# A change to a kernel

A Trainium2 kernel in raw Bass. Each change is traced through the code before it is run; then its result is given, and at the end why.

## The inputs

From the reference program:

~~~python
D_MODEL = 1024
BATCH = 1
SEQ = 512
DEPTH = 2
N_A_LAYERS = DEPTH // 2
N_B_LAYERS = DEPTH - N_A_LAYERS
HEAD_DIM = 64
MIX_WIDTH = D_MODEL
MEM_HEADS = 4
MEM_WIDTH = MEM_HEADS * HEAD_DIM
MAIN_WIDTH = MIX_WIDTH - MEM_WIDTH
CHUNK = 128
A_GROUPS = 6
A_GROUP_DIM = MAIN_WIDTH // A_GROUPS
FOX_HEADS = MAIN_WIDTH // HEAD_DIM
Q_BLOCK = 128
N_MEM = 256
D_FF = -(-8 * D_MODEL // (3 * 256)) * 256
RMS_EPS = 1e-6
LN_EPS = 1e-5
FORGET_BIAS = 4.0
DEPTH_2 = 1
GRID_W = 64
CTX_LEN = 256
RWKV_WIDTH = 512
RWKV_HEAD = 64
RWKV_HEADS = RWKV_WIDTH // RWKV_HEAD
DECAY_LORA = 32
AAA_LORA = 32
GATE_LORA = 96
DIFF_WIDTH = D_MODEL - RWKV_WIDTH
DIFF_HEAD = 64
DIFF_HEADS = DIFF_WIDTH // (2 * DIFF_HEAD)
D_FF_2 = 2816
CONV_W = 3
ROPE_THETA = 10000.0
NORM_EPS = 1e-6
LN_X_EPS = 64e-5
SUBLN_EPS = 1e-5
ATTN_SCALE = DIFF_HEAD ** -0.5
RWKV_COLS = 3 * RWKV_WIDTH + DECAY_LORA + AAA_LORA + GATE_LORA
DIFF_QK = DIFF_HEADS * 2 * DIFF_HEAD
DIFF_V = DIFF_HEADS * 2 * DIFF_HEAD
def setup_inputs(seed=0):
    out = dict(first_inputs(seed))
    for name, value in second_inputs(seed + 1).items():
        if name != "x":
            out[name + "_2"] = value
    return out
def setup_inputs(seed=0):
    import zlib
    import numpy as np
    out = dict(_drawn_inputs(seed))
    spreads = {}
    factors = {'ln_mem': 5.145,
     'ln_v_b': 5.96,
     'b_forget': 28.248,
     'b_mod_2': 3.492,
     'g_pre_mix_2': 6.924,
     'g_post_mix_2': 8.0,
     'g_pre_ffn_2': 5.818,
     'g_post_ffn_2': 8.0,
     'w2_fwd_2': 43.373,
     'a0_fwd_2': 8.0,
     'a2_fwd_2': 5.32,
     'w2_bwd_2': 41.506,
     'a0_bwd_2': 8.0,
     'a2_bwd_2': 5.351,
     'k_a_2': 2.724,
     'r_k_2': 3.559,
     'ln_x_w_2': 200.0,
     'ln_x_b_2': 200.0,
     'lam_q1_2': 8.0,
     'lam_k1_2': 8.0,
     'lam_q2_2': 39.027,
     'lam_k2_2': 8.0,
     'subln_w_2': 200.0,
     'ffn_conv_b_2': 8.0,
     'ln_shared': 5.384,
     'c_ctx_2': 2.803,
     'w0_fwd_2': 6.923,
     'w0_bwd_2': 6.378,
     'k_k_2': 44.321}
    for name, (base, spread) in spreads.items():
        noise = np.random.default_rng([zlib.crc32(name.encode()), seed]).standard_normal(out[name].shape)
        drawn = base * np.exp(spread * noise) if base else spread * noise
        out[name] = jnp.asarray(drawn.astype(out[name].dtype))
    for name, factor in factors.items():
        out[name] = (out[name] * factor).astype(out[name].dtype)
    return out
~~~

## The kernel

This version passes the check below. Parts that the changes do not touch are left out, as marked.

~~~python
from contextlib import ExitStack
import numpy as np
import concourse.bass as bass
from concourse import mybir
F32 = mybir.dt.float32
ALU = mybir.AluOpType
ACT = mybir.ActivationFunctionType
AX_X = mybir.AxisListType.X
P = 128
D = 1024
KD = D // P
S = 512
NM = 256
NC_CTX = 256
D_FF = 2816
KF = D_FF // P
# ... lines 17 to 48 left out
class Chain:
    def __init__(self, eng, sem):
        self.eng, self.sem, self.count, self.per, self.i, self.k = eng, sem, 0, 0, None, 0
    def link(self, ins):
        ins.then_inc(self.sem, 1)
        if self.i is None:
            self.count += 1
            self.eng.wait_ge(self.sem, self.count)
        else:
            self.k += 1
            self.eng.wait_ge(self.sem, self.i * self.per + (self.count + self.k))
    def enter(self, i, per):
        self.i, self.per, self.k = i, per, 0
    def leave(self, trips):
        assert self.k == self.per, (self.k, self.per)
        self.count += trips * self.per
        self.i = None
# ... lines 66 to 129 left out
        mm = pe.transpose(bank[:, j * P:(j + 1) * P], b, k.ident)
# ... lines 131 to 160 left out
    def scalar(k, act):
        load_rows(k, act, 1)
        load_root_table(k, act)
        for c in range(KD):
            pre_square_scalar(k, act, norm, c)
        root_scalar(k, act, norm)
# ... lines 167 to 177 left out
        self.before, k.outs = k.outs, k.outs + KD * len(outs)
        self.nth, k.norms = k.norms, k.norms + 1
        s = k.norm_sems
        self.squared, self.added, self.summed, self.inverted, self.rooted, self.normed = (s[x] for x in NORM_SIGNALS)
# ... lines 182 to 198 left out
def norm_tensor(k, pe, j, bank):
    pe.wait_ge(j.added, KD * (j.nth + 1))
    pe.matmul(bank[:, :j.n], k.means, j.acc, start=True, stop=True).then_inc(j.summed, 1)
# ... lines 202 to 221 left out
        mm = pe.matmul(out[r, :], k.means[:, 0:32], sq[:, t * P:(t + 1) * P], start=start, stop=stop)
# ... lines 223 to 225 left out
        mm = pe.matmul(out[:, t * P:(t + 1) * P], k.ident[:, 32 * t:32 * t + 1].broadcast_to([P, P]), root, start=True, stop=True)
# ... lines 227 to 241 left out
        self.nth, k.posts = k.posts, k.posts + 1
        s = k.post_sems
        self.squared, self.added, self.summed, self.rooted, self.inverted, self.spread, self.scaled, self.moved, self.renewed = (
            s[x] for x in POST_SIGNALS)
# ... lines 246 to 250 left out
def post_add_vector(k, dve, j, n):
# ... lines 252 to 254 left out
    dve.wait_ge(j.added, (KD - 3) * j.nth + n - 1)
    dve.tensor_tensor(j.acc, j.acc, j.sq[:, (n - 1) % 2, :], ALU.add).then_inc(j.added, 1)
def post_sum_tensor(k, pe, j):
    pe.wait_ge(j.added, (KD - 3) * (j.nth + 1))
# ... lines 259 to 261 left out
        mm = column_sums(k, pe, j.sums, j.sq[:, (n - 1) % 2, :], False, n == KD - 1)
    mm.then_inc(j.summed, 1)
def root_scalar(k, act, j):
    act.wait_ge(j.summed, j.nth + 1)
    act.activation(j.root, j.sums, ACT.Sqrt, bias=k.eps).then_inc(j.rooted, 1)
def invert_vector(k, dve, j):
    dve.wait_ge(j.rooted, j.nth + 1)
    dve.reciprocal(j.root, j.root).then_inc(j.inverted, 1)
def spread_tensor(k, pe, j):
    pe.wait_ge(j.inverted, j.nth + 1)
    spread_columns(k, pe, j.rstd, j.root).then_inc(j.spread, 1)
def update_vector(k, dve, j):
    own = k.bank[TMP_BANK]
    dve.wait_ge(j.spread, j.nth + 1)
    for what, c in UPDATE_ORDER:
# ... lines 277 to 292 left out
        else:
            n = 2 * (len(VECTOR_CHUNKS) * j.nth + VECTOR_CHUNKS.index(c))
            dve.wait_ge(j.renewed, n + 1)
            dve.tensor_tensor(k.H[:, c, :], k.H[:, c, :], own, ALU.add).then_inc(j.renewed, 1)
def update_pool(k, pool, j):
    for n, c in enumerate(POOL_CHUNKS):
        pool.wait_ge(j.scaled, len(POOL_CHUNKS) * j.nth + n + 1)
        pool.tensor_tensor(k.H[:, c, :], k.H[:, c, :], j.tmp[:, n % 3, :], ALU.add).then_inc(j.moved, 1)
def wait_updated(eng, j, c):
    if c in POOL_CHUNKS:
        eng.wait_ge(j.moved, len(POOL_CHUNKS) * j.nth + POOL_CHUNKS.index(c) + 1)
    else:
        eng.wait_ge(j.renewed, 2 * (len(VECTOR_CHUNKS) * j.nth + VECTOR_CHUNKS.index(c)) + 2)
SQUARES = 6
class PreNorm:
    def __init__(self, k, src, outs, scratch, post=None):
        self.src, self.outs, self.post = src, outs, post
        self.sq, self.root = view(k.M, scratch, SQUARES, S), view(k.M, scratch + SQUARES * S, P)
        self.sums, self.rstd = k.bank[SUM_BANK][:, P:2 * P], k.bank[PRE_BANK]
        self.before, k.outs = k.outs, k.outs + KD * len(outs)
        self.nth, k.pres = k.pres, k.pres + 1
# ... lines 314 to 317 left out
def pre_square_scalar(k, act, j, c):
    if j.post:
        wait_updated(act, j.post, c)
    else:
        act.wait_ge(k.turn_read, c + 1)
# ... lines 323 to 328 left out
        mm = column_sums(k, pe, j.sums, j.sq[:, c % SQUARES, :], c == 0, c == KD - 1)
# ... lines 330 to 337 left out
def shift_scalar(k, act, j):
    for gain, dst, shift in j.outs:
        if shift is None:
            continue
# ... lines 342 to 344 left out
class Phase:
    soft = False
    first_scalar = None
    def __init__(self, name, sync=None, tensor=None, vector=None, scalar=None, pool=None):
        self.name, self.sync, self.tensor, self.vector, self.scalar, self.pool = name, sync, tensor, vector, scalar, pool
    def steps(self, engine):
        step = {"sync": self.sync, "tensor": self.tensor, "vector": self.vector, "scalar": self.scalar, "pool": self.pool}[engine]
        return step if isinstance(step, list) else [step] if step else []
    def done(self, engine):
        return [step for step in self.steps(engine) if step]
def block_feature(pe, bank, w, c0, m, rhs, kc, k0=0, start=True, stop=True):
    for q in range(kc):
        mm = pe.matmul(bank, w[:, q, c0:c0 + m], rhs(k0 + q), start=start and q == 0, stop=stop and q == kc - 1)
    return mm
def settle(k, pe, phase):
    for other, s in k.phase_end.items():
        if other != "tensor":
            pe.wait_ge(s, k.phase_index[phase] + 1)
class Lead:
# ... lines 364 to 375 stand in the diff
    return mm
def build(nc, a, out, stop=None, consts=None):
    k = Kit()
    k.a = a
    with ExitStack() as ctx:
        k.M = ctx.enter_context(nc.sbuf_tensor("sbuf", [P, WORDS], F32))
        k.psum = ctx.enter_context(nc.psum_tensor("psum", [P, 8 * 512], F32))
        k.bank = [k.psum[:, 512 * i:512 * (i + 1)] for i in range(8)]
        names = []
        def sem(name):
            names.append(name)
            return ctx.enter_context(nc.semaphore(name))
        k.sem = sem
        M = k.M
        k.ident = M[:, O_CST:O_CST + P]
# ... lines 391 to 393 left out
        k.H = view(M, O_H, KD, S)
        k.memT = view(M, O_MEM, KD, NM)
        k.ctxT = view(M, O_CTX, KD, NC_CTX)
        k.slot = lambda n, kc, cols: view(M, O_RING + n * SLOT_WORDS, kc, cols)
# ... lines 398 to 404 stand in the diff
        k.pre_sems = {s: sem(f"pre_{s}") for s in PRE_SIGNALS}
        k.pres, k.shifts = 0, 0
# ... lines 407 to 410 left out
        k.up, k.down = {x: sem(f"up_{x}") for x in UP_SIGNALS}, {x: sem(f"down_{x}") for x in DOWN_SIGNALS}
        k.phase_end = {e: sem(f"phase_end_{e}") for e in ("tensor", "vector", "scalar", "pool")}
        k.row_sources = {}
        for t, rows in enumerate(ROWS):
            r = 0
            for name, n in rows:
# ... lines 417 to 421 left out
                elif name.startswith("rwkv_tap"):
                    src = a["rwkv_conv_2"][0, int(name[-1]), 0:12 * P].rearrange("(c p) -> c p", p=P)
                elif name.startswith("ffn_tap"):
                    src = a["ffn_conv_2"][0, int(name[-1])].rearrange("(c p) -> c p", p=P)
                elif name == "rwkv_wl_taps":
# ... lines 427 to 430 left out
                k.row_sources[name] = (t, r, n, 0, w, src)
                r += n
# ... lines 433 to 441 stand in the diff
            for other, s in k.phase_end.items():
                if other != me and not (me == "tensor" and phases[n].soft):
                    eng.wait_ge(s, n + 1)
        @block.sync
        def _(sp):
            k.sp_stream = Stream(k, sp)
            for ph in phases:
                for step in ph.done("sync"):
                    step(k, sp)
        @block.tensor
        def _(pe):
            k.pe_stream = Stream(k, pe)
            for n, ph in enumerate(phases):
# ... lines 455 to 457 left out
        @block.vector
        def _(dve):
            k.dve = Chain(dve, k.dve_steps)
            for n, ph in enumerate(phases):
# ... lines 462 to 464 left out
        @block.scalar
        def _(act):
            k.act = Chain(act, k.act_steps)
            for n, ph in enumerate(phases):
                for step in ph.done("scalar"):
                    step(k, act)
# ... lines 471 to 477 stand in the diff
                boundary(pool, "pool", n)
A_A = O_ARENA
A_B = A_A + KD * S
A_MIX = A_B + KD * S
A_Y = A_MIX + KD * S
# ... lines 483 to 487 left out
A_MN = A_HID
# ... lines 489 to 502 left out
def norm_phase(k, name, pre, post, fills=None):
# ... lines 504 to 517 left out
    def scalar(k, act):
        root_scalar(k, act, post)
        if not pre:
            return
        for c in range(KD):
            pre_square_scalar(k, act, pre, c)
            if fills and fills.scalar and c == KD - 3:
                fills.scalar(k, act)
        root_scalar(k, act, pre)
        shift_scalar(k, act, pre)
# ... lines 528 to 535 left out
    def pool(k, pool):
        update_pool(k, pool, post)
    return Phase(name, sync=fills.sync if fills else None, tensor=tensor, scalar=scalar, vector=vector, pool=pool)
def joined(first, second):
    def both(name):
        a, b = (p.done(name) for p in (first, second))
        return (lambda k, eng: [step(k, eng) for step in a + b]) if a + b else None
    return Phase(second.name, **{name: both(name) for name in ("sync", "tensor", "vector", "scalar", "pool")})
# ... lines 544 to 547 left out
def mem_projection(k, L):
    t0 = k.plan
    k.plan += 2
    MN, KM, VM = view(k.M, A_MN, KD, NM) if L == 0 else k.memT, view(k.M, A_KM, 2, NM), view(k.M, A_VM, 2, NM)
# ... lines 552 to 574 left out
    return Phase(phase.name, sync=each("sync", other.done("sync") + phase.done("sync")), tensor=steps,
                 vector=each("vector", phase.done("vector") + other.done("vector")),
                 scalar=each("scalar", phase.done("scalar") + other.done("scalar")), pool=phase.pool)
# ... lines 578 to 580 left out
def input_projection_a(k, aside, lead):
# ... lines 582 to 584 left out
    A, U, V, QM = view(M, A_A, KD, S), view(M, A_B, 6, S), view(M, A_V, 4, MAIN), view(M, A_QM, 2, S)
# ... lines 586 to 612 left out
    def tensor(k, pe):
        for h in range(4):
            if h % 2 == 0:
                wt = k.pe_stream.take(KD, 256)
# ... lines 617 to 660 left out
    def scalar(k, act):
        def gelu(u, dst):
            seven.wait_added(act, u, "c12")
            act.activation(dst, dst, ACT.Gelu_apprx_tanh)
        for h in range(4):
            if h == 2:
                for c in range(KD):
                    act.wait_ge(k.turn_read, KD + 1 + c // 2 + 1)
                    norm_square_scalar(k, act, aside, c)
            act.wait_ge(k.half_done, 2 * t0 + h + 1)
            act.activation(U[:, h, :], k.bank[h], ACT.Gelu_apprx_tanh).then_inc(read, 1)
        for u in range(len(units)):
            seven.copy(act, u)
            if u == 1:
                norm_root_scalar(k, act, aside)
                gelu(0, U[:, 4:6, :])
            elif 2 <= u <= 4:
                gelu(u - 1, V[:, :, (u - 2) * 256:(u - 1) * 256])
# ... lines 679 to 682 left out
    turned, st = k.sem("ws_turned"), k.sem("v_stats")
# ... lines 684 to 711 left out
    def scalar(k, act):
        act.wait_ge(st, 1)
        act.activation(mv[:, :, 1:2], mv[:, :, 1:2], ACT.Sqrt).then_inc(rooted, 1)
# ... lines 715 to 740 left out
def attention_output(k, L, w, post):
# ... lines 742 to 745 left out
    scored, maxed, raised, _, turned, copied, halved, valued, inverted, spread, spread_read, taken = (
        k.attention[x] for x in ATTENTION_SIGNALS)
# ... lines 748 to 766 left out
    NEGC, MIX, Y = view(M, A_NEGC, S), view(M, A_MIX, KD, S), view(M, A_Y, KD, S)
    PT, PTM, PR, SP = view(M, A_PT, 2, 8, S), view(M, A_PT, 2, 4, S), view(M, A_PR, 4, S), view(M, A_SP, 2, S)
# ... lines 769 to 771 left out
    bank_of = lambda b: k.bank[b if b < 6 else b - 6]
# ... lines 773 to 853 left out
    def tensor(k, pe):
        tiles = {}
        def block(b, q):
            if q == 0 and b % 2 == 0:
                tiles[b // 2] = k.pe_stream.take(KD, 256)
            if q == 0 and b >= 6:
                pe.wait_ge(read, r0 + b - 5)
            if b == 0 and (q >= 6 or fox):
                pe.wait_ge(taken, by_pair(q - 6 + fox if q >= 6 else q))
            mm = pe.matmul(bank_of(b), tiles[b // 2][:, q, (b % 2) * P:(b % 2) * P + P], MIX[:, q, :], start=q == 0, stop=q == KD - 1)
            if q == KD - 1:
                mm.then_inc(k.half_done, 1)
        early = iter([(b, q) for q in range(6) for b in range(4)])
# ... lines 867 to 995 left out
class Seven:
# ... lines 997 to 999 left out
        self.product, self.sum, self.copied, self.added, self.inputs = (k.seven[x] for x in SEVEN_SIGNALS)
# ... lines 1001 to 1007 left out
    def wait_tile(self, eng, u):
        n = self.t0 + self.units[u].tile
        eng.wait_ge(self.k.tile_landed[n % SLOTS], 16 * (n // SLOTS + 1))
# ... lines 1011 to 1017 left out
    def wait_added(self, eng, u, c):
        eng.wait_ge(self.added, len(ADDS) * (self.base + u) + ADDS.index(c) + 1)
    def wait_copied(self, eng, u):
        eng.wait_ge(self.copied, self.base + u + 1)
    def bank(self, p):
        return self.k.bank[SEVEN_ORDER.index(p)][:, 0:N2]
    def multiply(self, pe, u, p):
# ... lines 1025 to 1049 left out
        else:
            mm.then_inc(self.product, 1)
    def copy(self, act, u):
# ... lines 1053 to 1055 left out
        act.activation(self.CP[:, 0, :], self.bank(1), ACT.Copy).then_inc(self.copied, 1)
# ... lines 1057 to 1064 left out
    def weight_sums(self, dve, u):
        A11, A12, A21, A22 = self.quarters(u)
        self.wait_tile(dve, u)
        if u >= 2:
            self.wait_product(dve, u - 2, 5)
        dve.tensor_tensor(self.sums(u, 1), A21, A22, ALU.add).then_inc(self.sum, 1)
        self.wait_sum(dve, u, 1)
        dve.tensor_tensor(self.sums(u, 2), self.sums(u, 1), A11, ALU.subtract).then_inc(self.sum, 1)
        dve.tensor_tensor(A21, A11, A21, ALU.subtract).then_inc(self.sum, 1)
# ... lines 1074 to 1078 left out
    def add(self, dve, u, c):
# ... lines 1080 to 1090 left out
        dve.tensor_tensor(out, base, flat(self.bank(p)), ALU.add).then_inc(self.added, 1)
class Unit:
    def __init__(self, tile, x, turned, inputs, out, by_token=False):
        self.tile, self.inputs, self.out, self.by_token = tile, inputs, out, by_token
        self.x = (x[:, 0:4, 0:N2], x[:, 0:4, N2:S], x[:, 4:8, 0:N2], x[:, 4:8, N2:S])
        self.turned = [turned[:, n, :, :] for n in range(4)]
def input_projection_b(k, lead):
# ... lines 1098 to 1100 left out
    A, B = view(M, A_A, KD, S), view(M, A_B, KD, S)
# ... lines 1102 to 1113 left out
    units = [Unit(2, B, TB, first + 1, feature(K, 4))]
    units += [Unit(3 + c, B, TB, first + 1, token(c), True) for c in range(3)]
# ... lines 1116 to 1124 left out
        sp.dma_start(NEGC[64:76, :], NEGC[0:12, :]).then_inc(k.bf_in, 16)
    def tensor(k, pe):
        for h in range(4):
# ... lines 1128 to 1135 stand in the diff
                if u == 0 and SEVEN_ORDER.index(p) < 4:
                    pe.wait_ge(read, SEVEN_ORDER.index(p) + 1)
                seven.multiply(pe, u, p)
            k.pe_stream.n += 1
            if u == FORGET:
                wt = k.pe_stream.take(KD, 12)
                block_feature(pe, k.bank[7][0:12, :], wt, 0, 12, lambda q: B[:, q, :], KD).then_inc(k.half_done, 2)
    def scalar(k, act):
        for h in range(4):
            act.wait_ge(k.half_done, 2 * t0 + h + 1)
            act.activation(K[:, h, :], k.bank[h], ACT.Copy).then_inc(read, 1)
        for u in range(len(units)):
            seven.copy(act, u)
            if u == FORGET + 1:
                act.wait_ge(k.half_done, 2 * (t0 + 7))
                act.activation(Z, k.bank[7][0:12, :], ACT.Copy).then_inc(read, 1)
            if u == FORGET + 2:
                act.wait_ge(logged, 1)
                k.act.link(act.activation(E, E, ACT.Exp, scale=-1.0))
                act.activation(E, E, ACT.Ln, bias=1.0).then_inc(logged, 1)
        act.activation(k.M[0:1, O_SML + 205:O_SML + 206], k.eps[0:1, :], ACT.Exp)
    def vector(k, dve):
        seven.input_sums(dve, 0)
        seven.weight_sums(dve, 0)
# ... lines 1160 to 1195 left out
UNITS = KF // 2
UP_ORDER = [(p, t) for p in (1, 2, 6, 5, 7, 4, 3) for t in range(2)][:-1]
UP_SUMS = [(1, 0), (2, 0), (1, 1), (2, 1), (3, 0), (3, 1), (4, 0), (4, 1)]
ADDS = ("c11", "u2", "v2", "u3", "c22", "c21", "c12")
# ... lines 1200 to 1208 left out
def hidden_quarters(k, pairs=slice(0, UNITS)):
    HID = view(k.M, A_HID, UNITS, 2, S)[:, pairs]
    TH = [view(k.M, o, UNITS, N2)[:, pairs] for o in F_TH if o is not None]
    return (HID[:, :, 0, 0:N2], HID[:, :, 0, N2:S], HID[:, :, 1, 0:N2], HID[:, :, 1, N2:S]), TH
def ffn_up(k, name, nth, w1, w2, c1, c2, lead, conv=None, aside=None):
# ... lines 1214 to 1216 left out
    A, HID = view(M, A_A, KD, S), view(M, A_HID, KF, S)
# ... lines 1218 to 1222 left out
    B = (A[:, 0:4, 0:N2], A[:, 0:4, N2:S], A[:, 4:8, 0:N2], A[:, 4:8, N2:S])
# ... lines 1224 to 1226 left out
    bank_of = lambda u, p, t: k.bank[running(u, p, t) % 8][:, 0:N2]
    def nth_of(order, u, *what):
        return (nth * UNITS + u) * len(order) + order.index(what) + 1
    product = lambda u, p, t: nth_of(UP_ORDER, u, p, t)
    summed = lambda u, i, t: nth_of(UP_SUMS, u, i, t)
    copied = lambda u, t: 2 * (nth * UNITS + u) + t + 1
    added = lambda u, c, t: 2 * (len(ADDS) * (nth * UNITS + u) + ADDS.index(c)) + t + 1
    conv_unit = lambda u, n: 4 * u + n
    gated = lambda u, n: 2 * (UNITS * nth + u) + n
    def tile(u, t):
        return k.slot((t0 + 2 * u + t) % SLOTS, KD, 256)
# ... lines 1238 to 1242 left out
    def wait_tile(eng, u, t):
        n = t0 + 2 * u + t
        eng.wait_ge(k.tile_landed[n % SLOTS], 16 * (n // SLOTS + 1))
# ... lines 1246 to 1292 left out
    def scalar(k, act):
        for u in range(UNITS):
            copies(k, act, u)
            if aside and 1 <= u <= KD:
                norm_square_scalar(k, act, aside, u - 1)
            for n, (b, c) in enumerate(((1, "c21"), (0, "c12"))):
                act.wait_ge(s["added"], added(u, c, gate))
                act.activation(TG[:, b, :], TG[:, b, :], ACT.Silu).then_inc(s["gated"], 1)
# ... lines 1301 to 1318 left out
    def vector(k, dve):
# ... lines 1320 to 1323 left out
        def weight_sums(u):
            for i, t in UP_SUMS[0:6]:
                A11, A12, A21, A22 = quarters(u, t)
                if i == 1:
                    wait_tile(dve, u, t)
                    if u >= 1:
                        wait_product(dve, u - 1, 5, t)
                    ins = dve.tensor_tensor(sums(t, 1), A21, A22, ALU.add)
                elif i == 2:
                    dve.wait_ge(s["sum"], summed(u, 1, t))
                    ins = dve.tensor_tensor(sums(t, 2), sums(t, 1), A11, ALU.subtract)
                else:
                    ins = dve.tensor_tensor(A21, A11, A21, ALU.subtract)
                ins.then_inc(s["sum"], 1)
                yield
# ... lines 1339 to 1344 left out
        def add(u, c):
            p, b, n = {"c11": (2, 0, 0), "u2": (6, None, 1), "v2": (5, 0, 1), "u3": (7, None, 2), "c22": (5, 1, 1),
                       "c21": (4, 1, 0), "c12": (3, 0, 1)}[c]
            for t in range(2):
# ... lines 1349 to 1353 left out
                else:
                    dve.wait_ge(s["added"], added(u, {"v2": "u2", "u3": "u2", "c22": "u3", "c21": "u3", "c12": "v2"}[c], t))
                wait_product(dve, u, p, t)
                dve.tensor_tensor(out, base, bank_of(u, p, t), ALU.add).then_inc(s["added"], 1)
        def gated_products(u):
            dve.wait_ge(s["added"], added(u, "c12", 1))
# ... lines 1360 to 1364 left out
        def conv_products(u):
            for n, b in enumerate((1, 0)):
                for t in range(2):
                    x, y = CT[:, t, b, :], conv_out(u, t, b)
                    dve.wait_ge(s["added"], added(u, "c12", 1))
# ... lines 1370 to 1380 left out
        def hidden_sums(u):
# ... lines 1382 to 1385 left out
            t4().then_inc(s["hidden"], 1)
# ... lines 1387 to 1415 left out
    ph = Phase(name, sync=sync, tensor=tensor, vector=vector, scalar=conv_scalar if conv else scalar)
    ph.soft = True
    return ph
def ffn_down(k, name, nth, w, post, up, aside=None):
# ... lines 1420 to 1422 left out
    Y = view(M, A_Y, KD, S)
    w = w.rearrange("(j h p) n -> p h j n", h=2, p=P)
    SB = {1: view(M, A_A, UNITS, P), 2: view(M, A_A + UNITS * P, UNITS, P), 4: view(M, F_FREE, UNITS, P)}
    CP = view(M, F_FREE + UNITS * P, 3, N2)
    B, TH = hidden_quarters(k)
    rhs_of = {1: B[0], 2: B[2], 6: TH[1], 5: TH[0], 7: B[1], 4: TH[2], 3: B[3]}
# ... lines 1429 to 1431 left out
    bank_of = lambda g, p: k.bank[(order.index((g, p)) + 2) % 7][:, 0:N2]
    product = lambda g, p: nth * len(order) + order.index((g, p)) + 1
    added = lambda g, c: (nth * G + g) * len(ADDS) + ADDS.index(c) + 1
    copied = lambda g: nth * G + g + 1
    summed = lambda g, i: 4 * (nth * G + g) + i
    def tile(g, what):
        return k.slot((t0 + 4 * g + ("11", "12", "22", "21").index(what)) % SLOTS, UNITS, P)
    def wait_tile(eng, g, what):
        n = t0 + 4 * g + ("11", "12", "22", "21").index(what)
        eng.wait_ge(k.tile_landed[n % SLOTS], 16 * (n // SLOTS + 1))
    def sync(k, sp):
        for g in range(G):
            for h, b in ((0, 0), (1, 0), (1, 1), (0, 1)):
# ... lines 1445 to 1463 stand in the diff
                pe.wait_ge(s["sum"], summed(g, {6: 2, 5: 4, 7: 4, 3: 4}[p]))
# ... lines 1465 to 1472 stand in the diff
                elif q == 0 and p == 3:
                    mm.then_inc(k.half_done, 2)
            mm.then_inc(s["product"], 1)
        k.pe_stream.n += 4 * G
        post_sum_tensor(k, pe, post)
    def vector(k, dve):
        def weight_sums(g):
            A11, A12, A21, A22 = (tile(g, x) for x in ("11", "12", "21", "22"))
            for x in ("11", "12", "22", "21"):
                wait_tile(dve, g, x)
            if g >= 1:
                dve.wait_ge(s["product"], product(g - 1, 5))
            dve.tensor_tensor(SB[1], A21, A22, ALU.add).then_inc(s["sum"], 1)
            dve.wait_ge(s["sum"], summed(g, 1))
            dve.tensor_tensor(SB[2], SB[1], A11, ALU.subtract).then_inc(s["sum"], 1)
            dve.tensor_tensor(A21, A11, A21, ALU.subtract).then_inc(s["sum"], 1)
            dve.wait_ge(s["sum"], summed(g, 2))
            if g >= 1:
                dve.wait_ge(s["product"], product(g - 1, 3))
            dve.tensor_tensor(SB[4], A12, SB[2], ALU.subtract).then_inc(s["sum"], 1)
        def add(g, c):
            p, b, n = {"c11": (2, 0, 0), "u2": (6, None, 1), "v2": (5, 0, 1), "u3": (7, None, 2), "c22": (5, 1, 1),
                       "c21": (4, 1, 0), "c12": (3, 0, 1)}[c]
            out = CP[:, n, :] if b is None else Y[:, 2 * g + b, n * N2:n * N2 + N2]
            base = {"c11": CP[:, 0, :], "u2": CP[:, 0, :], "v2": CP[:, 1, :], "u3": CP[:, 1, :], "c22": CP[:, 2, :],
                    "c21": CP[:, 2, :], "c12": out}[c]
            if c in ("c11", "u2"):
                dve.wait_ge(s["copied"], copied(g))
            else:
# ... lines 1502 to 1511 stand in the diff
            post_add_vector(k, dve, post, 2 * g)
            add(g, "c12")
            if g + 1 < G:
                weight_sums(g + 1)
            post_add_vector(k, dve, post, 2 * g + 1)
    def scalar(k, act):
        if aside:
            norm_root_scalar(k, act, aside)
        else:
            load_root_table(k, act)
        def copy(g):
            act.wait_ge(s["product"], product(g, 1))
            if g >= 1:
                act.wait_ge(s["added"], added(g - 1, "u2"))
            act.activation(CP[:, 0, :], bank_of(g, 1), ACT.Copy).then_inc(s["copied"], 1)
        def square(g, b):
            act.wait_ge(s["added"], added(g, ("c12", "c21")[b]))
            post_square_scalar(k, act, post, 2 * g + 1 - b, post.src[:, 2 * g + b, :])
        for g in range(G):
            if g == 0:
                copy(0)
            if g + 1 < G:
                copy(g + 1)
            square(g, 1)
            square(g, 0)
    return Phase(name, sync=sync, tensor=tensor, vector=vector, scalar=scalar)
def first_block_phases(k, stop):
# ... lines 1539 to 1543 left out
    A, B, Y, MN = view(M, A_A, KD, S), view(M, A_B, KD, S), view(M, A_Y, KD, S), view(M, A_MN, KD, NM)
    g = lambda name, base: (lambda c: col(k, name, base + c))
    ad = Adaptive(k)
    ph = []
    for L in range(2):
# ... lines 1549 to 1562 left out
        post = PostNorm(k, Y, g("ln_mix_post", 8 * L), A_SCR)
        stage = attention_output(k, L, k.a["w_out"][L], post)
        pre = PreNorm(k, k.H, [(g("ln_ffn_pre", 8 * L), A, None)], A_HID, post)
        ph.append(joined(stage, norm_phase(k, f"ffn_norm{L}", pre, post, ad.fills(k))))
        lead = Lead(ph[-1], pre)
# ... lines 1568 to 1574 left out
        post = PostNorm(k, Y, g("ln_ffn_post", 8 * L), A_SCR)
        stage = ffn_down(k, f"ffn_down{L}", L, k.a["w_ffn_down"][L], post, f"ffn_up{L}", aside)
# ... lines 1577 to 1590 left out
CH = 64
# ... lines 1592 to 1635 left out
RW = regions([(R_TMP, WORDS), (A_A, A_B), (O_RING, O_VEC)],
# ... lines 1637 to 1641 left out
        self.rows_out, self.turned = k.sem("mod_rows_out"), k.sem("mod_turned")
# ... lines 1643 to 1651 left out
        turned = [k.bank[b][:, 256:260].rearrange("p (n two) -> p n two", two=2) for b in banks[1:]]
# ... lines 1653 to 1678 left out
        def scalar(k, act):
            act.wait_ge(k.half_done, 2 * (t0 + 4))
            act.activation(rows[0:98, :], out[0:98, :], ACT.Copy).then_inc(self.rows_out, 1)
# ... lines 1682 to 1690 left out
        ph = Phase(f"mods{g}", sync=sync, tensor=[products, None, turn], vector=vector, scalar=scalar)
        ph.first_scalar = first_scalar if g == 0 else None
# ... lines 1693 to 1695 left out
        for name, (v, c, which, plus) in (("gx", ("g_pre_mix_2", 8, 0, 1.0)), ("gc", ("g_pre_mix_2", 8, 1, 1.0)),
                                          ("gf", ("g_pre_ffn_2", 32, 0, 1.0)), ("pm", ("g_post_mix_2", 16, 0, 0.0)),
                                          ("pf", ("g_post_ffn_2", 40, 0, 0.0))):
# ... lines 1699 to 1703 left out
def mod_col(k, c, which=0):
# ... lines 1705 to 1709 left out
def diff_projection(k, lead):
# ... lines 1711 to 1713 left out
    A, C = view(M, A_A, KD, S), k.ctxT
# ... lines 1715 to 1720 left out
    L = view(M, D_LAM, 4, HEAD)
    prod = view(M, D_P, 2, HEAD)
    lam = view(M, O_SML + 100, 4)
    turned, dots, exps, roped = k.sem("rotated"), k.sem("lam_dots"), k.sem("lam_exps"), k.sem("roped")
# ... lines 1725 to 1739 left out
    def tensor(k, pe):
        for h, half in enumerate(halves):
            if h % 2 == 0:
                wt = k.pe_stream.take(KD, 256)
# ... lines 1744 to 1793 left out
    def scalar(k, act):
        act.wait_ge(dots, 1)
        act.activation(lam[:, 0:2], lam[:, 0:2], ACT.Exp).then_inc(exps, 1)
# ... lines 1797 to 1805 left out
    scored, maxed, raised, ready, turned, copied, valued, taken = (
        k.attention[x] for x in ("scored", "maxed", "raised", "ready", "turned", "copied", "valued", "taken"))
# ... lines 1808 to 1909 left out
    ph = Phase("diff_attention", tensor=tensor, vector=vector, scalar=scalar)
    ph.soft = True
# ... lines 1912 to 1919 left out
        mm = pe.matmul(out[32 * t:32 * t + 32, :], floor[:, h, t:t + 1].broadcast_to([P, 32]), k.ident, start=False, stop=True)
    mm.then_inc(summed, 1)
def latents(k, pe, what):
    W, A, C = view(k.M, A_MIX, KD, 160), view(k.M, A_A, KD, S), k.ctxT
# ... lines 1924 to 1930 left out
    bank, rhs, chunks = {"context": (k.bank[1][:, :NC_CTX], C, range(KD)), "first": (k.bank[0], A, range(0, KD // 2)),
# ... lines 1932 to 1937 left out
def diff_spread(k, pe):
    inverted, spread, n0 = k.diffpost[3], k.attention["spread"], k.attention_count["spread"]
# ... lines 1940 to 1943 left out
def diff_post(k, mods):
# ... lines 1945 to 1947 left out
    spread, n0 = k.attention["spread"], k.attention_count["spread"]
    g = M[:, O_SML + 110:O_SML + 111]
    products, _, turn = mods.tensor
    def scalar(k, act):
        mods.scalar(k, act)
        act.wait_ge(summed, 4)
        act.activation(ROOT.rearrange("p a b -> p (a b)"), k.bank[7], ACT.Sqrt, scale=D / P).then_inc(rooted, 1)
# ... lines 1955 to 1969 left out
    ph = Phase("diff_post", sync=mods.sync, tensor=tensor, vector=vector, scalar=scalar)
    ph.soft = True
# ... lines 1972 to 1975 left out
    def tile(name, rows, off, n):
        o = R_MASK + TILES[name] + off
        return k.M[rows, o:o + n]
# ... lines 1979 to 1998 left out
def rwkv_projection(k):
# ... lines 2000 to 2002 left out
    A, C = view(M, A_A, KD, S), k.ctxT
# ... lines 2004 to 2054 left out
    def tensor(k, pe):
        steps = begin(k, "tensor", pe)
        for n, (x, f) in enumerate(items):
            if n < 2:
                continue
            if n % 2 == 0:
                wt = k.pe_stream.take(KD, 256)
# ... lines 2062 to 2198 left out
    ph = Phase("rwkv_projection", sync=sync, tensor=tensor, vector=vector, scalar=scalar)
    ph.soft = True
# ... lines 2201 to 2204 left out
HEADS = (slice(0, CH), slice(CH, 2 * CH))
def by_head(pe, out, lhsT, rhs, start=True, stop=True):
    for h in HEADS:
        mm = pe.matmul(out[h], lhsT[h], rhs[h], start=start, stop=stop)
# ... lines 2209 to 2211 left out
        mm = pe.matmul(out[o], lhsT[h], rhs[h], start=start, stop=stop)
    return mm
def rwkv_loop(k):
# ... lines 2215 to 2219 left out
    B = [[v(RW["B"] + 512 * (2 * n + d), 4, 2, CH) for d in range(2)] for n in range(2)]
    K = [[v(RW["K"] + 512 * (2 * n + d), 4, 2, CH) for d in range(2)] for n in range(2)]
    GB, GK = ([v(RW[x] + 1024 * n, 8, 2, CH) for n in range(2)] for x in ("GB", "GK"))
    XY = [v(RW["X"] + 1024 * n, 2, 8, CH) for n in range(2)]
    Y, X = [x[:, 0] for x in XY], [x[:, 1] for x in XY]
# ... lines 2225 to 2230 left out
    ident = [k.ident[h, h] for h in HEADS]
# ... lines 2232 to 2251 left out
    product = lambda d: k.bank[4][:, 256 * d:256 * d + 256].rearrange("p (f t) -> p f t", f=4)
# ... lines 2253 to 2262 left out
        wait = lambda name, value: pe.wait_ge(sems[name], value)
# ... lines 2264 to 2320 left out
                mm.then_inc(sems["turned"], 1)
# ... lines 2322 to 2441 left out
        wait = lambda name, value: act.wait_ge(sems[name], value)
# ... lines 2443 to 2457 left out
        def tokens_copied(value, dst, bank, scale=1.0):
# ... lines 2459 to 2499 left out
        wait = lambda name, value: dve.wait_ge(sems[name], value)
# ... lines 2501 to 2605 left out
    def pool(k, pool):
        wait = lambda name, value: pool.wait_ge(sems[name], value)
        def loff(g, lv):
            if lv == 0:
                wait("gb", g + 1)
            if g >= 1:
                wait("t_done", halves(g - 1, lv, 1))
            pool.tensor_tensor(split(LOFF[lv]), split(GB[g % 2][:, :, 0, :]), both_level(lv), ALU.mult).then_inc(sems["loff"], 1)
        both_level = lambda lv: mask(k, "level", 2 * lv * CH, 2 * CH).rearrange("p (d w) -> p d w", d=2).unsqueeze(2).broadcast_to(
            [P, 2, 4, CH])
        for n in range(-1, NCH):
            g = n + 1
            if g < NCH:
                loff(g, 0)
                wait("y_init", g + 1)
                pool.tensor_tensor(Y[g % 2], Y[g % 2], mask(k, "eye", 0, CH).unsqueeze(1).broadcast_to([P, 8, CH]), ALU.add).then_inc(
                    sems["eye"], 1)
                loff(g, 1)
                if exps_in(n) is not None:
                    wait("prods", prep(exps_in(n), 0))
                for lv in range(2, LEVELS):
                    loff(g, lv)
# ... lines 2628 to 2634 left out
def mixer_output(k, w, post):
# ... lines 2636 to 2640 left out
    AB, G, SQ = view(M, A_A, 4, S), view(M, A_A + 4 * S, 4, S), view(M, R_KK, 2, S)
# ... lines 2642 to 2646 left out
    made, gates, gated, centred, copied, inverted, spread, scaled, mixed = (
        k.sem(f"mixer_{x}") for x in ("made", "gates", "gated", "centred", "copied", "inverted", "spread", "scaled", "mixed"))
    squared, summed, rooted = k.head_sems
    n0 = 4
# ... lines 2651 to 2654 left out
    late, early = list(range(4)), list(range(4, KD))
# ... lines 2656 to 2661 left out
    def tensor(k, pe):
# ... lines 2663 to 2668 left out
        def sums(f):
            pe.wait_ge(squared, n0 + f + 1)
            if f == 1:
                pe.wait_ge(gated, 2)
            elif f >= 2:
                pe.wait_ge(rooted, n0 + f - 1)
# ... lines 2675 to 2711 left out
        pe.wait_ge(rooted, n0 + 4)
# ... lines 2713 to 2724 left out
    def scalar(k, act):
        load_root_table(k, act)
        for f in range(3):
            act.wait_ge(gates, f + 1)
            act.activation(G[:, f, :], gate_bank(f), ACT.Copy).then_inc(gated, 1)
        def square(f):
            act.wait_ge(centred, f + 1)
            if f >= 2:
                act.wait_ge(summed, n0 + f - 1)
            act.activation(SQ[:, f % 2, :], y_bank(f), ACT.Square).then_inc(squared, 1)
        def root(f):
            act.wait_ge(summed, n0 + f + 1)
            act.activation(ROOT[:, f, :], sum_bank(f)[:, f * P:(f + 1) * P], ACT.Sqrt, bias=eps, scale=1.0 / HEAD).then_inc(rooted, 1)
            act.activation(MIX[:, f, :], y_bank(f), ACT.Copy, scale=col(k, "ln_x_w_2", f)).then_inc(copied, 1)
# ... lines 2739 to 2743 left out
        act.activation(G[:, 3, :], gate_bank(3), ACT.Copy).then_inc(gated, 1)
# ... lines 2745 to 2748 left out
    def vector(k, dve):
        dve.memset(eps, LN_X_EPS)
        dve.scalar_tensor_tensor(out=CENTRE, in0=mask(k, "headsum", 0, P), scalar=-1.0 / HEAD, in1=k.ident, op0=ALU.mult,
# ... lines 2752 to 2755 left out
        def invert(f):
            dve.wait_ge(rooted, n0 + f + 1)
# ... lines 2758 to 2770 left out
        for b in range(KD):
            dve.wait_ge(k.half_done, 2 * t0 + b + 1)
            dve.tensor_copy(OUT[:, b, :], block_bank(b)).then_inc(read, 1)
# ... lines 2774 to 2780 stand in the diff
    ph = []
    ph += [diff_projection(k, k.second_lead), diff_attention(k)]
    k.adaptive.rows = k.memT.rearrange("p a b -> p (a b)")[:, 0:256]
    mods = k.adaptive.fills(k, (5, 3, 4, 5, 6))
    ph.append(diff_post(k, mods))
# ... lines 2786 to 2788 left out
    post = PostNorm(k, Y, lambda c: derived_col(k, "pm", c), A_SCR)
    stage = mixer_output(k, k.a["w_out_2"][0], post)
    pre = PreNorm(k, k.H, [(lambda c: derived_col(k, "gf", c), A, lambda c: mod_col(k, 24 + c))], A_HID, post)
    ph.append(joined(stage, norm_phase(k, "ffn_norm2", pre, post, k.adaptive.fills(k))))
    lead = Lead(ph[-1], pre)
# ... lines 2794 to 2796 left out
             "bias": VCOL["ffn_conv_b_2"] + off} for off in (0, KF)]
    w = k.a["w_up_2"][0]
# ... lines 2799 to 2829 stand in the diff
        'g_post_mix_2', 'g_pre_ffn_2', 'g_post_ffn_2', 'w_in_2', 'rwkv_conv_2', 'w0_fwd_2', 'w2_fwd_2', 'a0_fwd_2',
        'a2_fwd_2', 'w0_bwd_2', 'w2_bwd_2', 'a0_bwd_2', 'a2_bwd_2', 'g2_2', 'k_k_2', 'k_a_2', 'r_k_2', 'ln_x_w_2',
        'ln_x_b_2', 'lam_q1_2', 'lam_k1_2', 'lam_q2_2', 'lam_k2_2', 'subln_w_2', 'w_out_2', 'w_up_2', 'ffn_conv_2',
        'ffn_conv_b_2', 'w_down_2']
def shape_constants():
    p = np.arange(P)
    ident = np.eye(P, dtype=np.float32)
# ... lines 2837 to 2885 left out
~~~

## The check

Each version is built for the chip and then run in the instruction-level simulator with its race detector on. The run must end, and the outputs must be finite and agree with the reference within bounds. A version can fail by a data race, a semaphore race, a deadlock, NaN or inf, wrong values, a read of memory that it has not written, or a refusal by the build. The simulator fills memory that was never written with NaN and refuses most reads of bytes that still belong to an earlier tile. The race detector takes semaphore waits and drains, with what follows from them, as order. Queue order serves between TensorE's matmuls and transposes, except in the row-tile case below; on another engine it does not order a compute instruction's write after an earlier compute instruction's read, whatever the distance. It also counts as data races, when nothing orders them, two engines on one PSUM bank and 32-partition quadrant, reads included; two matmuls from different row tiles of one tiling mode into one bank and quadrant; and two Pool instructions in which different Q7 cores both read or both write the same 16 partitions, the cores being counted from each operand's start partition. A wait on an engine's compute instruction covers its earlier compute instructions. Most reads of SBUF or PSUM bytes last written under another tensor's name are refused, padding included.

## Change 1, to the kernel above

~~~diff
--- before.py
+++ after.py
@@ -364,12 +364,13 @@
     def __init__(self, phase, norm):
         self.phase, self.norm = phase.name, norm
         phase.soft = True
-    def block(self, k, pe, bank, w, rhs):
+    def block(self, k, pe, bank, w, rhs, settled=True):
         for q in range(KD):
             pe.wait_ge(self.norm.normed, self.norm.before + q + 1)
             mm = pe.matmul(bank, w[:, q, 0:P], rhs(q), start=q == 0, stop=q == KD - 1)
         mm.then_inc(k.half_done, 1)
-        settle(k, pe, self.phase)
+        if settled:
+            settle(k, pe, self.phase)
 def block_token(pe, bank, act_chunk, w, kc):
     for q in range(kc):
         mm = pe.matmul(bank, act_chunk(q), w[:, q, :], start=q == 0, stop=q == kc - 1)
@@ -398,7 +399,7 @@
         k.const_in, k.mem_in, k.ctx_in, k.rows_in, k.rows_clear = (sem(x) for x in ("const_in", "mem_in", "ctx_in", "rows_in", "rows_clear"))
         k.x_in = [sem(f"x_in{n}") for n in range(4)]
         k.turned, k.turn_read, k.out_sent, k.half_done = sem("turned"), sem("turn_read"), sem("out_sent"), sem("half_done")
-        k.dve_steps, k.act_steps, k.pool_steps = sem("dve_steps"), sem("act_steps"), sem("pool_steps")
+        k.dve_steps, k.act_steps = sem("dve_steps"), sem("act_steps")
         k.norms, k.sums, k.posts, k.outs = 0, 0, 0, 0
         k.norm_sems = {s: sem(f"norm_{s}") for s in NORM_SIGNALS}
         k.post_sems = {s: sem(f"post_{s}") for s in POST_SIGNALS}
@@ -433,9 +434,8 @@
         k.n_rows = len(k.row_sources)
         phases = first_block_phases(k, stop)
         if stop is None or stop.endswith("2"):
-            phases += second_block_phases(k, stop)
+            phases += second_block_phases(k, stop, out)
         k.phase_index = {p.name: n for n, p in enumerate(phases)}
-        phases.append(final_phase(k, out))
         block = ctx.enter_context(nc.Block())
         def boundary(eng, me, n):
             eng.drain().then_inc(k.phase_end[me], 1)
@@ -471,7 +471,6 @@
                 boundary(act, "scalar", n)
         @block.gpsimd
         def _(pool):
-            k.pool = Chain(pool, k.pool_steps)
             for n, ph in enumerate(phases):
                 for step in ph.done("pool"):
                     step(k, pool)
@@ -1128,8 +1127,10 @@
             if h % 2 == 0:
                 wt = k.pe_stream.take(KD, 256)
             if h == 0:
-                lead.block(k, pe, k.bank[0], wt, lambda q: B[:, q, :])
+                lead.block(k, pe, k.bank[0], wt, lambda q: B[:, q, :], settled=False)
             else:
+                if h == 2:
+                    settle(k, pe, lead.phase)
                 block_feature(pe, k.bank[h], wt, (h % 2) * P, P, lambda q: B[:, q, :], KD).then_inc(k.half_done, 1)
         for u in range(len(units)):
             for p in SEVEN_ORDER:
@@ -1445,19 +1446,31 @@
                 c = 256 * g + P * b
                 k.sp_stream.load(w[:, h, :, c:c + P], UNITS, P)
     def tensor(k, pe):
+        def piece(p, what, chunks):
+            for q in chunks:
+                if p == 1 or q == UNITS - 1:
+                    pe.wait_ge(k.up["hidden"], nth * UNITS + q + 1)
+                mm = pe.matmul(bank_of(0, p), tile(0, what)[:, q, :], rhs_of[p][:, q, :], start=q == 0, stop=q == UNITS - 1)
+            return mm
+        early = ((1, "11"), (2, "12"))
+        for t, (p, what) in enumerate(early):
+            pe.wait_ge(k.up["added"], 2 * (len(ADDS) * ((nth + 1) * UNITS - 1) + ADDS.index("c22")) + t + 1)
+            wait_tile(pe, 0, what)
+            piece(p, what, range(UNITS - 1))
+        for p, what in early:
+            piece(p, what, (UNITS - 1,)).then_inc(s["product"], 1)
+        settle(k, pe, up)
+        if aside:
+            norm_tensor(k, pe, aside, k.bank[7])
         for n, (g, p) in enumerate(order):
+            if n < len(early):
+                continue
             if n >= 7:
                 h, q = order[n - 7]
                 if q == 1:
                     pe.wait_ge(s["copied"], copied(h))
                 else:
                     pe.wait_ge(s["added"], added(h, LAST_READ[q]))
-            if (g, p) == (0, 1):
-                pe.wait_ge(k.up["added"], 2 * (len(ADDS) * ((nth + 1) * UNITS - 1) + ADDS.index("c22")) + 1)
-            elif (g, p) == (0, 2):
-                settle(k, pe, up)
-                if aside:
-                    norm_tensor(k, pe, aside, k.bank[7])
             if p in (1, 2, 4):
                 wait_tile(pe, g, {1: "11", 2: "12", 4: "22"}[p])
             else:
@@ -1465,8 +1478,6 @@
             lhs = {1: "11", 2: "12", 4: "22", 7: "21"}
             wt = tile(g, lhs[p]) if p in lhs else SB[{6: 2, 5: 1, 3: 4}[p]]
             for q in range(UNITS):
-                if n == 0:
-                    pe.wait_ge(k.up["hidden"], nth * UNITS + q + 1)
                 mm = pe.matmul(bank_of(g, p), wt[:, q, :], rhs_of[p][:, q, :], start=q == 0, stop=q == UNITS - 1)
                 if q == 0 and p == 5:
                     mm.then_inc(k.half_done, 6)
@@ -1502,10 +1513,10 @@
                 dve.wait_ge(s["added"], added(g, {"v2": "u2", "u3": "u2", "c22": "u3", "c21": "u3", "c12": "v2"}[c]))
             dve.wait_ge(s["product"], product(g, p))
             dve.tensor_tensor(out, base, bank_of(g, p), ALU.add).then_inc(s["added"], 1)
+        weight_sums(0)
         if aside:
             norm_root_vector(k, dve, aside, k.bank[7])
             norm_scale_vector(k, dve, aside)
-        weight_sums(0)
         for g in range(G):
             for c in ADDS[:-1]:
                 add(g, c)
@@ -2774,7 +2785,7 @@
             if b >= 1:
                 post_add_vector(k, dve, post, b - 1)
     return Phase("mixer_output", sync=sync, tensor=tensor, vector=vector, scalar=scalar)
-def second_block_phases(k, stop):
+def second_block_phases(k, stop, out):
     M = k.M
     k.rope_in, k.rwkv_in = k.sem("rope_in"), k.sem("rwkv_in")
     A, Y = view(M, A_A, KD, S), view(M, A_Y, KD, S)
@@ -2799,31 +2810,47 @@
     ph.append(ffn_up(k, "ffn_up2", 2, w, w, 0, D_FF, lead, conv))
     post = PostNorm(k, Y, lambda c: derived_col(k, "pf", c), A_SCR)
     stage = ffn_down(k, "ffn_down2", 2, k.a["w_down_2"][0], post, "ffn_up2")
-    ph.append(joined(stage, norm_phase(k, "layer_norm2", None, post)))
+    ph.append(joined(stage, final_phase(k, out, post)))
     return ph
-def final_phase(k, out):
+def final_phase(k, out, post):
     X = view(k.M, A_A, 4, D)
-    turned, copied = k.turned, k.turn_read
+    turned, copied, last_copied = k.turned, k.turn_read, k.sem("final_last_copied")
     n0 = 2 * KD + 1
-    o = out[0].rearrange("(t p) d -> t p d", p=P)
+    o = out[0].rearrange("(t p) d -> p t d", p=P)
+    bank = lambda c: k.bank[2 + c % 5]
+    block = lambda c: X[:, :, c * P:(c + 1) * P]
+    turned_block = lambda c: bank(c).rearrange("p (t f) -> p t f", t=4)
+    GROUPS = ((0, 4), (4, 6), (6, 8))
+    LAST = KD - 1
     def tensor(k, pe):
-        for n in range(8):
-            if n >= 4:
-                pe.wait_ge(copied, n0 + n - 3)
-            for j in range(4):
-                f = (n % 2) * 4 + j
-                mm = pe.transpose(k.bank[n % 4][:, j * P:(j + 1) * P], k.H[:, f, (n // 2) * P:(n // 2 + 1) * P], k.ident)
+        spread_tensor(k, pe, post)
+        for c in range(KD):
+            wait_updated(pe, post, c)
+            if c >= 5:
+                pe.wait_ge(copied, n0 + c - 4)
+            for t in range(4):
+                mm = pe.transpose(bank(c)[:, t * P:(t + 1) * P], k.H[:, c, t * P:(t + 1) * P], k.ident)
             mm.then_inc(turned, 1)
+    def scalar(k, act):
+        root_scalar(k, act, post)
+        for c in range(LAST):
+            act.wait_ge(turned, n0 + c + 1)
+            act.activation(block(c), turned_block(c), ACT.Copy).then_inc(copied, 1)
     def vector(k, dve):
-        for n in range(8):
-            dve.wait_ge(turned, n0 + n + 1)
-            dve.tensor_copy(X[:, n // 2, (n % 2) * 512:(n % 2 + 1) * 512], k.bank[n % 4][:, :]).then_inc(copied, 1)
+        invert_vector(k, dve, post)
+        update_vector(k, dve, post)
+        dve.wait_ge(turned, n0 + KD)
+        dve.tensor_copy(block(LAST), turned_block(LAST)).then_inc(last_copied, 1)
+    def pool(k, pool):
+        update_pool(k, pool, post)
     def sync(k, sp):
-        for t in range(4):
-            sp.wait_ge(copied, n0 + 2 * t + 2)
-            sp.dma_start(o[t], X[:, t, :]).then_inc(k.out_sent, 16)
-        sp.wait_ge(k.out_sent, 64)
-    return Phase("final", sync=sync, tensor=tensor, vector=vector)
+        for a, b in GROUPS:
+            sp.wait_ge(copied, n0 + min(b, LAST))
+            if b == KD:
+                sp.wait_ge(last_copied, 1)
+            sp.dma_start(o[:, :, a * P:b * P], X[:, :, a * P:b * P]).then_inc(k.out_sent, 16)
+        sp.wait_ge(k.out_sent, 16 * len(GROUPS))
+    return Phase("final", sync=sync, tensor=tensor, vector=vector, scalar=scalar, pool=pool)
 _INS = ['x', 'mem', 'ln_mix_pre', 'ln_mix_post', 'ln_ffn_pre', 'ln_ffn_post', 'ln_mem', 'w_mem_kv', 'w_out',
         'w_ffn_gate', 'w_ffn_up', 'w_ffn_down', 'w_in_a', 'w_spatial', 'b_spatial', 'ln_v_g', 'ln_v_b', 'ln_shared',
         'w_shared_kv', 'b_forget', 'w_in_b', 'c_2', 'ctx_2', 'c_ctx_2', 'w_mod_2', 'b_mod_2', 'g_pre_mix_2',
~~~

### Trace

1. The hunks in order.
   - `Lead.block` gains `settled`.
   - `pool_steps` and `k.pool` go.
   - `second_block_phases` receives `out`, and the final phase is no longer appended separately.
   - `input_projection_b` runs h=0 and h=1 (banks 0, 1) before `settle`.
   - `ffn_down` tensor starts products (0,1) and (0,2) in banks 2 and 3 before `settle`, using `up["hidden"]`, `up["added"]` and `product`.
   - `ffn_down` vector moves `weight_sums(0)` ahead of the aside norm.
   - `final_phase` is rewritten. It is joined to `ffn_down2`, uses banks 2 to 6, X at A_A, `turned`, `turn_read` and a new `final_last_copied`, and sends three DMAs.

2. Early products, banks. `bank_of(0,1)` is (0+2)%7 = 2. `bank_of(0,2)` is 3 if (0,2) is second in `order`; that line is left out, but the old code hung its settle on (0,2). Does the up phase still use bank 3? `UP_ORDER` has 14 pairs before its cut. If `running` counts 14 per unit, unit 10 starts at 140%8 = 4: (1,·) 4,5; (2,·) 6,7; (6,·) 0,1; (5,·) 2,3; (7,·) 4,5; (4,·) 6,7; (3,·) 0,1. The last users of banks 2 and 3 are then (5,0) and (5,1), and c22 is the last add to read p=5. The waits are `... + ADDS.index("c22")) + t + 1`. `added` counts t=0 then t=1, so t=0 guards bank 2 and t=1 guards bank 3. This agrees with the old +1 for bank 2. `running` itself is not printed.

3. Early products, operands. p=1 reads `B[0]` and p=2 reads `B[2]`, both quarters of HID. For p=1, q=0..9 wait `hidden` >= nth*11+q+1. For p=2, q=0..9 follow on the same queue behind those waits. Each q=10 waits nth*11+11. The increment sits on `t4()`, the last hidden sum of a unit. A wait on it covers earlier DVE instructions, including those that wrote `B[2]`. Weights: `wait_tile(pe, 0, what)` precedes each piece, on tiles t0 and t0+1, the order in which sync loads them.

4. Can these waits block the up phase? Of the PE's work, the final `hidden` needs up products only. Those were issued earlier on the PE queue, since the up tensor step precedes this one. The tile loads depend on slot releases raised by earlier PE work, as far as printed. No cycle shows.

5. `product` values. Piece 1 has matmuls q=0..9, then piece 2 has q=0..9, then q=10 of each with one increment each: values base+1 and base+2. `copy(0)` waits base+1 and reads bank 2 while the PE writes bank 3, a different bank. Each bank has one `start` at q=0 and one open group, and interleaving groups across banks clears no other group's bits. The loop then resumes at n=2 with base+3. `half_done` increments for p=5 and p=3 stay in the loop, so 8 per group is kept.

6. Moved `weight_sums(0)`. It waits four tiles and writes SB[1], SB[2] at A_A and SB[4] at F_FREE. Could it wait on the aside norm? No: all four tiles come from sync, and g=0 has no product wait. The PE reaches `norm_tensor` after `settle` on the up phase, which DVE has already ended. ACT waits for the DVE's norm step, which now merely runs later. Could SB overlap aside's accumulator or source? A_A holds the up phase's input while aside squares are being made, so aside data cannot sit there during that phase. F_FREE against aside's scratch is not settled by the printed lines.

7. `input_projection_b`. h=0 waits `normed` up to before+8. h=1 then writes bank 1 from the same tile and the same B, so its data are ready. Is bank 1 still in use by the norm phase? Everything in the post update must finish before the last square, the closing sum and first eight `normed` values, so TMP, post rstd and sum reads are behind that wait. Only later users could collide: a second output scaling from PRE_BANK, or other work folded into that phase. PRE_BANK's number is left out. `settle` falls before h=2, so banks 2 and up stay guarded. The pieces at h=0 and h=1 raise `half_done` once each as before.

8. Final, bank entry. Without the old phase boundary, are banks 2 to 6 free of ffn_down readers? `spread_tensor` waits `inverted`, which follows `rooted`, which follows `summed`, which needs every square and add through g=3 c12. All DVE bank reads and ACT copies precede these, so they are ordered. During the update DVE reads post rstd and TMP_BANK. The chosen set 2 to 6 leaves 0, 1 and 7. The numbers of those banks are not printed.

9. Final, loop. PE c=0: `wait_updated`, four transposes into bank 2, `turned` = 18. c=4: bank 6. c=5: bank 2 after `copied` >= 18, ACT's copy of c=0. c=7: bank 4 after copied >= 20, the copy of c=2. ACT copies c=0..6, raising `copied` to 24. DVE copies c=7 after `turned` >= 25. The number of increments to `turned` stays 8, and n0 = 17 is the old base. Does the DVE's wait close a cycle? PE needs updates DVE issued earlier, pool's updates need `scaled` from earlier DVE work, and ACT needs only `turned`; none does.

10. Final, data. The bank viewed `p (t f)` holds token p of block t against feature f. X is `[P, 4, 1024]` and `block(c)` is `[P, 4, 128]`, so shapes match. X spans 4096 words from A_A, equal to KD*S, up to A_B. SB[1] and SB[2] lie inside; their last PE reads are ordered by step 8. Post squares coexist with SB in its first 2816 words in passing code; the remaining 1280 depend on A_SCR, not printed. ACT and DVE may both read and write PSUM/SBUF here.

11. Output DMAs. (0,4) waits 21, (4,6) waits 23, (6,8) waits 24 and `last_copied` 1. Since ACT alone raises `copied` in this phase, the values name chunks. `out_sent` is awaited only at its full 48. DRAM `p t d` slices match the source dims; together they cover columns 0..1023.

12. Names. `phase_index` now includes "final", and settle names `ffn_up2` and earlier only. Printed pool code in `rwkv_loop` and `update_pool` never uses `k.pool`, so its removal appears safe.

13. Weighing. No printed line gives a certain fault. The riskiest new access is the product into bank 3 before settle, closed by the c22 wait with t+1. Next are bank 1 ahead of settle and SB[4] ahead of the aside norm, each resting on unseen constants. The forecast is a pass.

Verdict before the run: it passes the check (chance of passing: 77 in 100).

### Result

The version passed the check. It also gave the right result on a Trainium2 chip.

## Why change 1 passed

A near version failed with a semaphore race:

~~~text
SemaphoreRace: DVE (I-18736) increments semaphore 110:turn_read from 24 to 25 and is not ordered after SP (I-494)'s wait for it >= 21, which can be met by Activation (I-20801) (incremented it to 21) and also by this update: on hardware the wait may pass after either.
~~~

From that version to this one:

~~~diff
--- before.py
+++ after.py
@@ -400,5 +400,5 @@
         k.x_in = [sem(f"x_in{n}") for n in range(4)]
         k.turned, k.turn_read, k.out_sent, k.half_done = sem("turned"), sem("turn_read"), sem("out_sent"), sem("half_done")
-        k.dve_steps, k.act_steps, k.pool_steps = sem("dve_steps"), sem("act_steps"), sem("pool_steps")
+        k.dve_steps, k.act_steps = sem("dve_steps"), sem("act_steps")
         k.norms, k.sums, k.posts, k.outs = 0, 0, 0, 0
         k.norm_sems = {s: sem(f"norm_{s}") for s in NORM_SIGNALS}
@@ -472,5 +472,4 @@
         @block.gpsimd
         def _(pool):
-            k.pool = Chain(pool, k.pool_steps)
             for n, ph in enumerate(phases):
                 for step in ph.done("pool"):
@@ -2816,5 +2815,5 @@
 def final_phase(k, out, post):
     X = view(k.M, A_A, 4, D)
-    turned, copied = k.turned, k.turn_read
+    turned, copied, last_copied = k.turned, k.turn_read, k.sem("final_last_copied")
     n0 = 2 * KD + 1
     o = out[0].rearrange("(t p) d -> p t d", p=P)
@@ -2842,10 +2841,12 @@
         update_vector(k, dve, post)
         dve.wait_ge(turned, n0 + KD)
-        dve.tensor_copy(block(LAST), turned_block(LAST)).then_inc(copied, 1)
+        dve.tensor_copy(block(LAST), turned_block(LAST)).then_inc(last_copied, 1)
     def pool(k, pool):
         update_pool(k, pool, post)
     def sync(k, sp):
         for a, b in GROUPS:
-            sp.wait_ge(copied, n0 + b)
+            sp.wait_ge(copied, n0 + min(b, LAST))
+            if b == KD:
+                sp.wait_ge(last_copied, 1)
             sp.dma_start(o[:, :, a * P:b * P], X[:, :, a * P:b * P]).then_inc(k.out_sent, 16)
         sp.wait_ge(k.out_sent, 16 * len(GROUPS))
~~~

The easiest place to break was the output count on `turn_read`. Here n0 = 2·8+1 = 17. ACT copies chunks 0 to 6 and takes `copied` from 17 to 24; SP waits 21, 23 and 24.

In the near version DVE's copy of chunk 7 raised the same semaphore to 25. DVE waited only for `turned` >= 25, and PE's chunk 7 waited only for `copied` >= 20, ACT's copy of chunk 2. Nothing put DVE's increment after ACT's copy of chunk 3. It could therefore be the increment that brings the count to 21, and SP would send chunks 0 to 3 with chunk 3 uncopied. That is the message's pair: SP's wait for >= 21, met by Activation or by DVE.

Now `.then_inc(last_copied, 1)` gives DVE its own semaphore. `min(b, LAST)` keeps the waits on ACT's counts, and `sp.wait_ge(last_copied, 1)` guards the last group. With one in-order incrementer, each value names a chunk. The deciding rule, that a wait must not be one that can be met by one increment and also, in its place, by another that is not ordered after the wait, comes from the message; the counts come from the code. The removed `pool_steps` hunks do not bear on this race.

The trace in hindsight. The forecast was right. Step 11 decided it: "ACT alone raises `copied` in this phase, the values name chunks". It did not work out how a second incrementer would reach 21, though step 9 had the needed numbers, the wait for 20 before chunk 7 and 25 for DVE. Step 13 ranked bank 3, bank 1 and SB[4] as riskiest, not this semaphore.

Step 2 rests on a guess about `running`, steps 6, 8 and 10 on left-out addresses and bank numbers, and step 7 on PRE_BANK. The pass shows that the checker found no conflict at those places. The chip run gave right values, which alone does not prove every order.

To carry over. When copies in one stage are split between two engines, check whether both raise the semaphore that a third engine waits on. For each wait, find whether the other engine's increment could come early enough to meet it.
